# Two-layer hybrid SSD and stick-breaking attention model with paged cache

A Trainium2 kernel in Tile, and a series of changes to it. Each change is traced through the code, then its result is given.

The kernel runs two layers over 592 token columns, each an FFN, a mixer and a second FFN, with activations held feature-major in SBUF. `gemm` streams weights by DMA, splits them into high and low parts, takes activations already split the same way, and accumulates three matmuls per block in PSUM pairs of tag "g". The mixer joins a chunked state-space scan over `CHUNKS` with stick-breaking attention over gathered pages, the prompt and the new tokens. Tiles come from pools whose tags share slots; a slot passes to the next tile of its tag once every access to the old tile is done. The framework generates all semaphores from the reads and writes of each tile, and accesses of two engines to one PSUM bank are serialized.

## The inputs

The reference program's inputs, by name, type and shape:

~~~text
x_prompt: float32 [1, 512, 1024]
x_sample: float32 [8, 8, 1024]
cache_k: float32 [2, 160, 128, 8, 64]
cache_v: float32 [2, 160, 128, 8, 64]
state_ssm: float32 [2, 8, 8, 64, 64]
state_conv: float32 [2, 8, 3, 768]
page_table: int32 [8, 16]
meta_tokens: float32 [16, 1024]
norm_ffn1: float32 [2, 1024]
ffn1_w_gu: float32 [2, 1024, 5632]
ffn1_w_down: float32 [2, 2816, 1024]
norm_mix: float32 [2, 1024]
w_in: float32 [2, 1024, 2824]
conv_w: float32 [2, 4, 768]
conv_b: float32 [2, 768]
dt_bias: float32 [2, 8]
A_log: float32 [2, 8]
D_skip: float32 [2, 8]
ssd_norm: float32 [2, 512]
q_norm: float32 [2, 64]
k_norm: float32 [2, 64]
sb_bias: float32 [2, 8]
sb_out_norm: float32 [2, 512]
w_out: float32 [2, 1024, 1024]
norm_ffn2: float32 [2, 1024]
ffn2_w_gu: float32 [2, 1024, 5632]
ffn2_w_down: float32 [2, 2816, 1024]
~~~

## The kernel

This version passes the check below. Parts that the changes do not touch are left out, as marked.

~~~python
from contextlib import ExitStack
import numpy as np
import concourse.bass as bass
import concourse.tile as tile
from concourse import mybir
F32 = mybir.dt.float32
F32R = mybir.dt.float32r
BF16 = mybir.dt.bfloat16
I32 = mybir.dt.int32
AF = mybir.ActivationFunctionType
ALU = mybir.AluOpType
PSUM = bass.MemoryType.PSUM
DRAM = bass.MemoryType.DRAM
D = 1024
KD = 8
DFF = 2816
NTOK = 592
NPHYS = 160
BIG = -30000.0
CHUNKS = [(0, 16), (16, 128), (144, 128), (272, 128), (400, 128), (528, 64)]
def const_arrays():
    p = np.arange(128)
# ... lines 23 to 79 left out
def pack(d):
    off, o = {}, 0
    for k, v in d.items():
        off[k] = (o, v.shape[1])
        o += v.shape[1]
    return off, np.ascontiguousarray(np.concatenate(list(d.values()), 1))
class Kern:
    def __init__(self, tc, ctx, I, O, CA, CM):
        self.tc, self.nc, self.I, self.O = tc, tc.nc, I, O
        self.CA, self.CM = CA, CM
        pool = lambda name, bufs, **kw: ctx.enter_context(tc.tile_pool(name=name, bufs=bufs, **kw))
# ... lines 91 to 103 left out
    def cst(self, shape, name, dt=F32):
        return self.cp.tile(shape, dt, name=name)
    def act(self, name, shape=None, dt=F32):
        return self.ap.tile(shape or [128, NTOK], dt, name=name, tag="a")
    def tmp(self, name, shape=None, dt=F32):
        return self.tp.tile(shape or [128, 620], dt, name=name, tag="t")
    XTAGS = ["dec", "dec", "hx", "hx", "e2", "xd", "xe", "yt"]
    def hidden(self, name):
        self.nh = (getattr(self, "nh", 0) + 1) % 16
        if self.nh < 2:
            return self.kv.tile([128, NTOK], F32R, name=name, tag="kn")
        return self.ap.tile([128, NTOK], F32R, name=name, tag="a")
    def ssd(self, name, shape, tag=None):
        tag = tag or name
        return self.xp.tile(shape, F32, name=name, tag=tag, bufs=self.XTAGS.count(tag))
    def xtiles(self):
        self.X = [self.xp.tile([128, NTOK], F32, name=f"x{k}", tag=t, bufs=self.XTAGS.count(t))
                  for k, t in enumerate(self.XTAGS)]
    def half(self, name, dt=F32R, shape=None):
        return self.hp_.tile(shape or [128, NTOK], dt, name=name, tag="xh")
    def att(self, name, shape=None):
        return self.pp.tile(shape or [128, 528], F32, name=name, tag="p")
    def small(self, name, shape, dt=F32, bufs=None):
        return self.sm.tile(shape, dt, name=name, tag=name, bufs=bufs)
    def bank(self, name, shape=None):
        return self.pg.tile(shape or [128, 512], F32, name=name, tag="g")
    def pair(self, name):
        return [self.bank(f"{name}{h}") for h in range(2)]
    def own(self, tag, shape):
        return self.pq.tile(shape, F32, name=tag, tag=tag)
    def mis(self, shape, name="mis"):
        return self.pm.tile(shape, F32, name=name, tag="pm")
    def cols(self, c0, n):
        self.c0, self.n = c0, n
        self.c1 = c0 + 2 * n
    def hv(self, t):
        return t[:, self.c0:self.c1].rearrange("p (a n) -> p a n", a=2)
    def each(self, ps, t):
        tv = self.hv(t)
        return [(ps[h][:, 0:self.n], tv[:, h, :]) for h in range(2)]
    def times_r(self, ps, t, P=128):
        tv, rv = self.hv(t), self.hv(self.R)
        for h in range(2):
            self.nc.vector.tensor_tensor(tv[0:P, h, :], ps[h][0:P, 0:self.n], rv[0:P, h, :], ALU.mult)
# ... lines 148 to 263 left out
    def pcl(self, nm, l, k):
        c, per = self.pcol[nm]
        c += l * per + k
        return self.par[:, c:c + 1]
# ... lines 268 to 308 left out
    def split_f(self, src, k):
        nc = self.nc
        a, b = self.c0, self.c1
        self.XH[k], self.XL[k] = self.half("mh"), self.half("ml")
        nc.scalar.activation(self.XH[k][:, a:b], src[:, a:b], AF.Copy)
        nc.vector.tensor_tensor(self.XL[k][:, a:b], src[:, a:b], self.XH[k][:, a:b].bitcast(F32), ALU.subtract)
# ... lines 315 to 330 left out
    def rsqrt(self, out, v):
        nc = self.nc
        nc.scalar.activation(out, v, AF.Sqrt)
        nc.vector.reciprocal(out, out)
        nc.vector.tensor_tensor(v, v, out, ALU.mult)
        nc.vector.scalar_tensor_tensor(v, v, -0.5, out, ALU.mult, ALU.mult)
        nc.vector.scalar_tensor_tensor(out, v, 1.5, out, ALU.add, ALU.mult)
    def norm_end(self):
# ... lines 339 to 347 left out
        R = self.cp.tile([128, NTOK], F32, name="R", tag="R")
        self.rsqrt(R[:, a:b], rv[:, a:b])
        self.R = R
    def raw(self, src, r0, nk, c0, ncol):
        t = self.wp.tile([128, 4, 256], F32, name="raw", tag="raw")
        self.nc.sync.dma_start(t[:, 0:nk, 0:ncol],
                               src[r0:r0 + nk * 128, c0:c0 + ncol].rearrange("(k p) c -> p k c", p=128))
        return t
    def split(self, t, nk, j):
        nc = self.nc
        hi = self.wp.tile([128, 4, 128], F32R, name="whi", tag="whi")
        lo = self.wp.tile([128, 4, 128], F32R, name="wlo", tag="wlo")
# ... lines 360 to 362 left out
        return hi, lo
    def mm3(self, ps, hi, lo, nk, XH, XL, first, last):
        nc = self.nc
        for h in range(2):
            for k in range(nk):
                for i, (w, x) in enumerate(((hi, XH[k]), (hi, XL[k]), (lo, XH[k]))):
                    nc.tensor.matmul(ps[h][:, 0:self.n], w[:, k, :], self.hv(x)[:, h, :],
                                     start=(first and k == 0 and i == 0),
                                     stop=(last and k == nk - 1 and i == 2))
    def gemm(self, src, r0, nk, c0, XH, XL, done, wide=2):
        kcs = []
        k = 0
        while k < nk:
            n = min(4, nk - k)
            kcs.append((k, n))
            k += n
        raws = {}
        def part(k, n, m, ps):
            if k not in raws:
                raws[k] = self.raw(src, r0 + k * 128, n, c0, wide * 128)
            hi, lo = self.split(raws[k], n, m)
            self.mm3(ps, hi, lo, n, XH[k:], XL[k:], k == 0, k + n == nk)
        for m in range(wide):
            ps = self.pair("g")
            for k, n in kcs:
                part(k, n, m, ps)
            done(m, ps)
    def ffn(self, wgu, wdn, after):
        nc = self.nc
        a, b = self.c0, self.c1
        R = self.R
        XH, XL = list(self.XH), list(self.XL)
        for j0, nj in ((0, 8), (8, 8), (16, 6)):
            HH, HL, gs = [], [], []
            def gate(m, ps):
                g = self.tmp("gs")
                self.times_r(ps, g)
                nc.scalar.activation(g[:, a:b], g[:, a:b], AF.Silu)
                gs.append(g)
            def up(m, ps):
                u = self.tmp("us")
                self.times_r(ps, u)
                nc.vector.tensor_tensor(u[:, a:b], u[:, a:b], gs.pop(0)[:, a:b], ALU.mult)
                hh, hl = self.hidden("hh"), self.hidden("hl")
                nc.scalar.activation(hh[:, a:b], u[:, a:b], AF.Copy)
                nc.vector.tensor_tensor(hl[:, a:b], u[:, a:b], hh[:, a:b].bitcast(F32), ALU.subtract)
                HH.append(hh)
                HL.append(hl)
            for p in range(nj // 2):
                c = (j0 + 2 * p) * 128
                self.gemm(wgu, 0, 8, c, XH, XL, gate)
                self.gemm(wgu, 0, 8, DFF + c, XH, XL, up)
            for mp in range(4):
                def down(mi, ps):
                    x = self.X[2 * mp + mi]
                    for p, v in self.each(ps, x):
                        nc.vector.scalar_tensor_tensor(v, p, 0.5, v, ALU.mult, ALU.add)
                    if j0 == 16:
                        after(2 * mp + mi)
                self.gemm(wdn, j0 * 128, nj, mp * 256, HH, HL, down)
    def mixer(self, l):
        nc, I, O = self.nc, self.I, self.O
        win = I["w_in"][l]
        R = self.R
        XH, XL = list(self.XH), list(self.XL)
        spill = self.dr.tile([KD, 128, NTOK], F32, name=f"spill{l}")
        for k in range(KD):
            nc.sync.dma_start(spill[k], self.X[k])
        self.l = l
        q = self.headed(win, 1288, "q_norm", "q")
        self.past_prepare(q)
        self.past()
        self.conv(win)
        self.dts(win)
        k = self.headed(win, 1800, "k_norm", "k")
        self.k_out(k)
        self.scan()
        self.gates(win, XH, XL)
        self.values(win)
        OT = q
        self.prompt_tail(q, k)
        self.new_keys(q, k)
        self.prompt_attn(q, k, OT)
        for m in range(4):
            nc.gpsimd.tensor_copy(OT[m][:, 512:528], self.tail[:, m, :])
            nc.gpsimd.tensor_copy(OT[m][:, 528:592], self.oP[:, m, :])
        if l == 1:
            self.cols(16, 288)
# ... lines 451 to 456 left out
        MH, ML = list(self.XH), list(self.XL)
        for half in range(2):
            for mp in range(4):
                def odone(mi, ps):
                    m = 2 * mp + mi
                    x = self.X[m]
                    for p, v in self.each(ps, x):
                        nc.vector.tensor_tensor(v, p, v, ALU.add)
                    if half:
                        self.norm_tile(m, "norm_ffn2", l)
                self.gemm(wo, half * 512, 4, mp * 256, MH[4 * half:], ML[4 * half:], odone)
        self.norm_end()
    def headed(self, win, c0, gain, nm):
        nc, R, l = self.nc, self.R, self.l
        T = []
        ss = self.mis([64, 296], "ss")
        def done(m, ps):
            t = self.act(nm)
            self.times_r(ps, t)
            s = self.tmp("hsq")
            nc.scalar.activation(s[:, self.c0:self.c1], t[:, self.c0:self.c1], AF.Square)
            sv = self.hv(s)
            i = len(T)
            for h in range(2):
                nc.tensor.matmul(ss[32 * h:32 * h + 32, 0:self.n], self.c_qsel[:, 32 * i:32 * i + 32], sv[:, h, :],
                                 start=(i == 0), stop=(i == 3))
            T.append(t)
        for p in range(2):
            self.gemm(win, 0, 8, c0 + p * 256, self.XH, self.XL, done)
        r = self.tmp("hr", [64, 296])
        v = self.tmp("hv", [64, 296])
        nc.scalar.activation(v[:, 0:self.n], ss[:, 0:self.n], AF.Identity, scale=1.0 / 64, bias=self.eps[0:64])
        self.rsqrt(r[:, 0:self.n], v[:, 0:self.n])
        g = self.pcl(gain, l, 0)
        for m in range(4):
            ps = self.pair("hb")
            for h in range(2):
                nc.tensor.matmul(ps[h][:, 0:self.n], self.c_hb[32 * h:32 * h + 32, m * 128:(m + 1) * 128],
                                 r[32 * h:32 * h + 32, 0:self.n], start=True, stop=True)
            for p, v2 in self.each(ps, T[m]):
                nc.vector.scalar_tensor_tensor(v2, v2, g, p, ALU.mult, ALU.mult)
        return T
    def tok_major(self, tiles, c, n, out):
        nc = self.nc
        ps = self.mis([128, 512], "tm")
        for m in range(4):
            nc.tensor.transpose(ps[0:n, m * 128:(m + 1) * 128], tiles[m][:, c:c + n], self.ident)
        nc.scalar.activation(out[0:n, :], ps[0:n, :], AF.Copy)
    def kv_dst(self, nm, b):
        if b < 5:
            n = 128 if b < 4 else 16
            return self.O[nm + "_prompt"][self.l, 0, b * 128:b * 128 + n].rearrange("t h d -> t (h d)"), b * 128, n
        return self.O[nm + "_sample"][self.l].rearrange("b t h d -> (b t) (h d)"), 528, 64
    def k_out(self, k):
        for b in range(6):
            dst, c, n = self.kv_dst("k", b)
            t = self.tmp("ko", [128, 512])
            self.tok_major(k, c, n, t)
            self.nc.sync.dma_start(dst, t[0:n, :])
    def values(self, win):
        nc, R = self.nc, self.R
        vt = []
        def done(m, ps):
            t = self.tmp("vt")
            self.times_r(ps, t)
            vt.append(t)
        for p in range(2):
            self.gemm(win, 0, 8, 2312 + p * 256, self.XH, self.XL, done)
        self.V = []
        for b in range(6):
            dst, c, n = self.kv_dst("v", b)
            t = self.half("vk", F32, [128, 512])
            self.tok_major(vt, c, n, t)
            nc.sync.dma_start(dst, t[0:n, :])
            self.V.append(t)
    def conv(self, win):
        nc, R, l, I, O = self.nc, self.R, self.l, self.I, self.O
        cs = self.small("cs", [128, 6, 24], bufs=1)
        sc = I["state_conv"][l].rearrange("b t c -> (b t) c")
        ps = self.mis([128, 6, 24], "csp")
        for h in range(2):
            t = self.tmp("cst", [24, 384])
            nc.sync.dma_start(t, sc[:, h * 384:(h + 1) * 384])
            for j in range(3):
                nc.tensor.transpose(ps[:, 3 * h + j, :], t[:, j * 128:(j + 1) * 128], self.ident[0:24, 0:24])
        nc.vector.tensor_copy(cs, ps)
        co = self.small("co", [128, 6, 27], bufs=1)
        self.XC = []
        def done(m, ps):
            j = len(self.XC)
            u = self.tmp("u")
            nc.gpsimd.memset(u[:, 0:3], 0.0)
            us = u[:, 531:619].rearrange("p (s c) -> p s c", c=11)
            nc.vector.tensor_tensor(u[:, 3:299], ps[0][:, 0:296], R[:, 0:296], ALU.mult)
            nc.vector.tensor_tensor(u[:, 299:531], ps[1][:, 0:232], R[:, 296:528], ALU.mult)
            nc.vector.tensor_tensor(us[:, :, 3:11], ps[1][:, 232:296].rearrange("p (s c) -> p s c", c=8),
                                    R[:, 528:592].rearrange("p (s c) -> p s c", c=8), ALU.mult)
            nc.gpsimd.tensor_copy(us[:, :, 0:3], cs[:, j, :].rearrange("p (s c) -> p s c", c=3))
            nc.gpsimd.tensor_copy(co[:, j, 0:3], u[:, 528:531])
            nc.gpsimd.tensor_copy(co[:, j, 3:27].rearrange("p (s c) -> p s c", c=3), us[:, :, 8:11])
            acc = self.tmp("cacc")
            w = [self.pcl("conv_w", l, t * 6 + j) for t in range(4)]
            nc.scalar.activation(acc[:, 0:616], u[:, 0:616], AF.Identity, scale=w[0], bias=self.pcl("conv_b", l, j))
            for t in range(1, 4):
                nc.vector.scalar_tensor_tensor(acc[:, 0:616], u[:, t:t + 616], w[t], acc[:, 0:616], ALU.mult, ALU.add)
            nc.scalar.activation(u[:, 0:616], acc[:, 0:616], AF.Sigmoid)
            xc = self.act("xc")
            nc.vector.tensor_tensor(xc[:, 0:528], acc[:, 0:528], u[:, 0:528], ALU.mult)
            av = acc[:, 531:619].rearrange("p (s c) -> p s c", c=11)[:, :, 0:8]
            uv = u[:, 531:619].rearrange("p (s c) -> p s c", c=11)[:, :, 0:8]
            nc.vector.tensor_tensor(xc[:, 528:592].rearrange("p (s c) -> p s c", c=8), av, uv, ALU.mult)
            self.XC.append(xc)
        for p in range(3):
            self.gemm(win, 0, 8, 512 + p * 256, self.XH, self.XL, done)
        ps = self.pair("cop")
        for j in range(6):
            nc.tensor.transpose(ps[j // 3][0:27, (j % 3) * 128:(j % 3) * 128 + 128], co[:, j, :], self.ident)
        for h in range(2):
            t = self.tmp("cot", [27, 384])
            nc.vector.tensor_copy(t, ps[h][0:27, 0:384])
            nc.sync.dma_start(O["conv_prompt"][l, 0][:, h * 384:(h + 1) * 384], t[0:3, :])
            nc.sync.dma_start(O["conv_sample"][l].rearrange("b t c -> (b t) c")[:, h * 384:(h + 1) * 384], t[3:27, :])
    def dts(self, win):
        nc, R, l = self.nc, self.R, self.l
        rw = self.small("dtr", [128, 8, 8], bufs=1)
        nc.sync.dma_start(rw, win[:, 1280:1288].rearrange("(k p) c -> p k c", p=128))
        wt = []
        for h in range(2):
            t = self.wp.tile([128, 4, 128], F32R, name="whi", tag="whi")
            nc.gpsimd.memset(t.bitcast(F32), 0.0)
            s = rw[:, 4 * h:4 * h + 4, :]
            nc.scalar.activation(t[:, :, 0:8], s, AF.Copy)
            nc.vector.tensor_tensor(t[:, :, 32:40], s, t[:, :, 0:8].bitcast(F32), ALU.subtract)
            wt.append(t)
        ps = self.pair("dtp")
        for k in range(KD):
            for i, x in enumerate((self.XH[k], self.XL[k])):
                for h in range(2):
                    nc.tensor.matmul(ps[h][:, 0:self.n], wt[k // 4][:, k % 4, :], self.hv(x)[:, h, :],
                                     start=(k == 0 and i == 0), stop=(k == 7 and i == 1))
        df = self.tmp("df")
        self.times_r(ps, df, 64)
        pt = self.mis([128, 6, 8], "dtt")
        nc.vector.memset(pt, 0.0)
        for c, (t0, L) in enumerate(CHUNKS):
            nc.tensor.matmul(pt[0:L, c, :], df[0:64, t0:t0 + L], self.c_dsel[0:64, :], start=True, stop=True)
        sm = lambda n: self.small(n, [128, 6, 8], bufs=1)
        x, e, t, t2, p, self.dt, self.dA = (sm(n) for n in ("dx", "de", "dtn", "dt2", "dp", "dtv", "dA"))
        bc = lambda a: a.unsqueeze(1).to_broadcast([128, 6, 8])
        nc.vector.tensor_tensor(x, pt, bc(self.hp[:, l * 8:l * 8 + 8]), ALU.add)
        nc.vector.scalar_tensor_tensor(e, x, -1.0, x, ALU.mult, ALU.max)
        nc.scalar.activation(e, e, AF.Exp, scale=-1.0)
        nc.vector.tensor_scalar(t, e, 2.0, None, ALU.add)
        nc.vector.reciprocal(t, t)
        nc.vector.tensor_tensor(t, t, e, ALU.mult)
        nc.vector.tensor_tensor(t2, t, t, ALU.mult)
        nc.vector.tensor_scalar(p, t2, 1.0 / 15, None, ALU.mult)
        for c in (13, 11, 9, 7, 5, 3):
            nc.vector.scalar_tensor_tensor(p, p, 1.0 / c, t2, ALU.add, ALU.mult)
        nc.vector.scalar_tensor_tensor(p, p, 1.0, t, ALU.add, ALU.mult)
        nc.vector.tensor_scalar(x, x, 0.0, None, ALU.max)
        nc.vector.scalar_tensor_tensor(self.dt, p, 2.0, x, ALU.mult, ALU.add)
        nc.vector.tensor_tensor(self.dA, self.dt, bc(self.nA[:, l * 8:l * 8 + 8]), ALU.mult)
    def scan(self):
        nc, l, I, O = self.nc, self.l, self.I, self.O
        hT = self.small("hT", [128, 256], bufs=1)
        for c, (t0, L) in enumerate(CHUNKS):
            self.chunk(c, t0, L, hT)
            if c == 4:
                ps = self.mis([128, 2, 128], "hps")
                for b in range(2):
                    nc.tensor.transpose(ps[:, b, :], hT[:, b * 128:(b + 1) * 128], self.ident)
                ho = self.tmp("ho", [128, 2, 128])
                nc.vector.tensor_copy(ho, ps)
                dst = O["ssm_prompt"][l, 0].rearrange("(g b a) p n -> a p b g n", g=2, b=2)
                for a in range(2):
                    for b in range(2):
                        nc.sync.dma_start(dst[a, :, b], ho[64 * a:64 * a + 64, b, :].rearrange("p (g n) -> p g n", g=2))
    def chunk(self, c, t0, L, hT):
        nc, l, I, O = self.nc, self.l, self.I, self.O
        XC = self.XC
        smp = c == 5
        tri = self.c_tri8[0:64, :] if smp else self.c_tri[0:L, 0:L]
        msk = self.m_n8d[0:64, :] if smp else self.m_nd[0:L, 0:L]
        dA = self.dA[0:L, c, :]
        dt = self.dt[0:L, c, :]
        pc = self.mis([128, 16], "pc")
        nc.tensor.matmul(pc[0:L, 0:8], tri, dA, start=True, stop=True)
        if smp:
            nc.tensor.matmul(pc[0:L, 8:16], self.c_one8[0:64, :], dA, start=True, stop=True)
        else:
            nc.tensor.matmul(pc[:, 8:16], self.c_ones[0:L, :], dA, start=True, stop=True)
        csn = self.small("csn", [128, 8])
        te = self.small("te", [128, 8])
        nc.vector.tensor_scalar(csn[0:L], pc[0:L, 0:8], -1.0, None, ALU.mult)
        nc.vector.tensor_tensor(te[0:L], pc[0:L, 8:16], csn[0:L], ALU.add)
        nc.scalar.activation(te[0:L], te[0:L], AF.Exp)
        if not smp:
            cd = self.small("cd", [128, 8])
            nc.scalar.activation(cd, pc[:, 8:16], AF.Exp)
        pt = self.mis([8, 128], "pct")
        nc.tensor.matmul(pt[:, 0:L], dA, tri, start=True, stop=True)
        cst = self.small("cst8", [8, 128], bufs=1)
        nc.vector.tensor_copy(cst[:, 0:L], pt[:, 0:L])
        E2 = self.ssd("e2", [128, 4, 128])
        if c > 0:
            pe = self.bank("pe", [128, 4, 128])
            for j in range(4):
                nc.tensor.matmul(pe[:, j, 0:L], self.c_hb[0:8, j * 128:(j + 1) * 128], cst[:, 0:L], start=True, stop=True)
            nc.scalar.activation(E2[:, :, 0:L], pe[:, :, 0:L], AF.Exp)
        dec = []
        for g in range(2):
            pd = self.mis([128, 4, L], "pd")
            nc.tensor.matmul(pd[0:L], self.m_id[0:L, 0:L], msk.unsqueeze(1).to_broadcast([L, 4, L]), start=True, stop=False)
            for h in range(4):
                nc.tensor.matmul(pd[0:L, h, :], dA[:, 4 * g + h:4 * g + h + 1].to_broadcast([L, L]), tri,
                                 start=False, stop=(h == 3))
            d = self.ssd("dec", [128, 4, L])
            for h in range(4):
                nc.scalar.activation(d[0:L, h, :], pd[0:L, h, :], AF.Exp, bias=csn[0:L, 4 * g + h:4 * g + h + 1])
            dec.append(d)
        cb = self.Cbd[0]
        for g in range(2):
            nc.gpsimd.tensor_copy(cb[64 * g:64 * g + 64, g, 0:L], XC[5][64 * g:64 * g + 64, t0:t0 + L])
        pS = self.mis([128, 2, L], "pS")
        nc.tensor.matmul(pS[0:L], XC[4][:, t0:t0 + L], cb[:, :, 0:L], start=True, stop=True)
        for g in range(2):
            nc.vector.tensor_tensor(dec[g][0:L], dec[g][0:L], pS[0:L, g, :].unsqueeze(1).to_broadcast([L, 4, L]), ALU.mult)
        px = self.mis([128, 8, 64], "px")
        for j in range(4):
            nc.tensor.transpose(px[0:L, 2 * j:2 * j + 2, :].rearrange("p a d -> p (a d)"), XC[j][:, t0:t0 + L], self.ident)
        xd = self.ssd("xd", [128, 8, 64])
        nc.vector.tensor_tensor(xd[0:L], px[0:L], dt.unsqueeze(2).to_broadcast([L, 8, 64]), ALU.mult)
        xe = self.ssd("xe", [128, 8, 64])
        nc.vector.tensor_tensor(xe[0:L], xd[0:L], te[0:L].unsqueeze(2).to_broadcast([L, 8, 64]), ALU.mult)
        pB = self.mis([128, 128], "pB")
        nc.tensor.transpose(pB[0:L, :], XC[4][:, t0:t0 + L], self.ident)
        bt = self.small("bt", [128, 128], bufs=1)
        nc.vector.tensor_copy(bt[0:L], pB[0:L])
        pY = self.bank("pY", [128, 4, 128])
        for h in range(8):
            nc.tensor.matmul(pY[64 * (h % 2):64 * (h % 2) + 64, h // 2, 0:L], xd[0:L, h, :],
                             dec[h // 4][0:L, h % 4, :], start=True, stop=True)
        if c > 0:
            pO = self.mis([128, 2, 2, 128], "pO")
            if smp:
                self.sample_state(pO, cb, E2, bt, xe)
            else:
                for b in range(2):
                    nc.tensor.matmul(pO[:, b, :, 0:L], hT[:, b * 128:(b + 1) * 128], cb[:, :, 0:L], start=True, stop=True)
            yt = self.ssd("yt", [128, 4, 128])
            yv = yt.rearrange("p (g b) t -> p g b t", g=2)[:, :, :, 0:L]
            nc.vector.tensor_tensor(yv, pO[:, :, :, 0:L].rearrange("p b g t -> p g b t"),
                                    E2.rearrange("p (g b) t -> p g b t", g=2)[:, :, :, 0:L], ALU.mult)
            nc.vector.tensor_tensor(yt[:, :, 0:L], yt[:, :, 0:L], pY[:, :, 0:L], ALU.add)
        else:
            yt = pY
        if not smp:
            pt2 = self.mis([128, 256], "pst")
            for g in range(2):
                nc.tensor.matmul(pt2[64 * g:64 * g + 64, :], bt[0:L, 64 * g:64 * g + 64],
                                 xe[0:L, 4 * g:4 * g + 4, :].rearrange("p h d -> p (h d)"), start=True, stop=True)
            if c == 0:
                nc.vector.tensor_copy(hT, pt2)
            else:
                for g in range(2):
                    hg = hT[64 * g:64 * g + 64, :].rearrange("p (h d) -> p h d", h=4)
                    nc.vector.tensor_tensor(hg, hg, cd[64 * g:64 * g + 64, 4 * g:4 * g + 4].unsqueeze(2).to_broadcast([64, 4, 64]), ALU.mult)
                nc.vector.tensor_tensor(hT, hT, pt2, ALU.add)
        for j in range(4):
# ... lines 727 to 762 left out
    def normed(self, tiles, groups, gains, inv, k0):
# ... lines 764 to 774 left out
        P = 64 * len(groups)
# ... lines 776 to 779 left out
        for g, grp in enumerate(groups):
# ... lines 781 to 784 left out
            for m in grp:
# ... lines 786 to 788 left out
                self.split_f(t, k0 + m)
    def gates(self, win, XH, XL):
        nc = self.nc
        a, b = self.c0, self.c1
        done_ = [0]
        def done(m, ps):
            y = self.XC[done_[0]]
            done_[0] += 1
            z, s = self.tmp("z"), self.tmp("zsg")
            self.times_r(ps, z)
            nc.scalar.activation(s[:, a:b], z[:, a:b], AF.Sigmoid)
            nc.vector.tensor_tensor(z[:, a:b], z[:, a:b], s[:, a:b], ALU.mult)
            nc.vector.tensor_tensor(y[:, a:b], y[:, a:b], z[:, a:b], ALU.mult)
        for p in range(2):
            self.gemm(win, 0, 8, p * 256, XH, XL, done)
    def mix_ssd(self):
        self.normed(self.XC, [(0, 1), (2, 3)], lambda m: self.pcl("ssd_norm", self.l, m), 1.0 / 256, 0)
    def mix_sb(self, OT):
        self.normed(OT, [(0, 1, 2, 3)], lambda m: self.pcl("sb_out_norm", self.l, m), 1.0 / 512, 4)
    def sigmoids(self, be, st, z, bias, nbias):
        nc = self.nc
        nc.scalar.activation(be, z, AF.Sigmoid, scale=0.125, bias=bias)
        nc.scalar.activation(st, z, AF.Sigmoid, scale=-0.125, bias=nbias)
    def stay(self, st, rows, a, b):
        sv = st[0:rows, a + 1:b][:, ::-1]
        self.nc.vector.tensor_tensor_scan(sv, sv, self.zero[0:rows].to_broadcast([rows, b - a - 1]), 1.0, ALU.mult, ALU.add)
# ... lines 815 to 821 left out
    def head_blocks(self, q, k, OT, m, hp, blocks, i):
# ... lines 823 to 844 left out
        wt = self.kv.tile([128, 512], F32, name="wp", tag="wp", bufs=1)
# ... lines 846 to 852 left out
    def prompt_tail(self, q, k):
        nc, l, V = self.nc, self.l, self.V
        self.tail = self.small("tail", [128, 4, 16], bufs=1)
        for hp in range(2):
            r0 = 64 * hp
            z = self.pair("z4")
            for m in range(4):
                for sgm in range(2):
                    nc.tensor.matmul(z[sgm][32 * m:32 * m + 32, 0:264], q[m][r0:r0 + 64, 496:528],
                                     k[m][r0:r0 + 64, 264 * sgm:264 * sgm + 264], start=True, stop=(sgm == 0),
                                     skip_group_check=True)
            nc.tensor.matmul(z[1][:, 232:264], self.m_id, self.m_n4, start=False, stop=True, skip_group_check=True)
            c = 2 * l + hp
            be, st = self.att("be4"), self.att("st4")
            for sgm in range(2):
                v = slice(264 * sgm, 264 * sgm + 264)
                self.sigmoids(be[:, v], st[:, v], z[sgm][:, 0:264], self.bt4[:, c:c + 1], self.bt4[:, 4 + c:5 + c])
            self.stay(st, 128, 0, 528)
            nc.vector.tensor_tensor(be[:, 0:527], be[:, 0:527], st[:, 1:528], ALU.mult)
            for kb in range(4):
                nc.tensor.transpose(z[0][:, kb * 128:(kb + 1) * 128], be[:, kb * 128:(kb + 1) * 128], self.ident)
            nc.tensor.transpose(z[1][0:16, 0:128], be[:, 512:528], self.ident)
            wt = self.kv.tile([128, 512], F32, name="wp", tag="wp", bufs=1)
            nc.scalar.activation(wt, z[0], AF.Copy)
            w5 = self.small("w5", [16, 128], bufs=1)
            nc.scalar.activation(w5, z[1][0:16, 0:128], AF.Copy)
            po = z[1][:, 256:320].rearrange("p (m q) -> p m q", m=4)
            for m in range(4):
                h = 2 * m + hp
                for kb in range(5):
                    if kb < 4:
                        lh, rh = V[kb][:, h * 64:(h + 1) * 64], wt[:, kb * 128 + 32 * m + 16:kb * 128 + 32 * m + 32]
                    else:
                        lh, rh = V[4][0:16, h * 64:(h + 1) * 64], w5[:, 32 * m + 16:32 * m + 32]
                    nc.tensor.matmul(po[r0:r0 + 64, m, :], lh, rh, start=(kb == 0), stop=(kb == 4))
            nc.vector.tensor_copy(self.tail[r0:r0 + 64], po[r0:r0 + 64])
    def new_keys(self, q, k):
        nc, l = self.nc, self.l
        zs = self.ssd("zs", [64, 8, 64], "e2")
        zv = zs.rearrange("p (m a) k -> p a m k", a=2)
        bv = self.b8[0:64, 8 * l:8 * l + 8].rearrange("p (m a) -> p a m", a=2)
        for hp in range(2):
            z = self.bank("zn", [64, 4, 64])
            r0 = 64 * hp
            nc.tensor.matmul(z, self.m_id[r0:r0 + 64, r0:r0 + 64],
                             self.m_n8s[r0:r0 + 64, :].unsqueeze(1).to_broadcast([64, 4, 64]),
                             start=True, stop=False, skip_group_check=True)
            for m in range(4):
                nc.tensor.matmul(z[:, m, :], q[m][r0:r0 + 64, 528:592], k[m][r0:r0 + 64, 528:592],
                                 start=False, stop=(m == 3), skip_group_check=True)
            nc.vector.tensor_tensor(zv[:, hp], z, bv[:, hp].unsqueeze(2).to_broadcast([64, 4, 64]), ALU.add)
        be = self.ssd("ben", [64, 8, 64], "xd")
        st = self.ssd("stn", [64, 8, 64], "xe")
        nc.scalar.activation(be, zs, AF.Sigmoid, scale=0.125)
        nc.scalar.activation(st, zs, AF.Sigmoid, scale=-0.125)
        for h in range(8):
            sv = st[:, h, 1:64][:, ::-1]
            nc.vector.tensor_tensor_scan(sv, sv, self.zero[0:64].to_broadcast([64, 63]), 1.0, ALU.mult, ALU.add)
        nc.vector.tensor_tensor(be[:, :, 0:63], be[:, :, 0:63], st[:, :, 1:64], ALU.mult)
        tot = self.small("totn", [64, 8], bufs=1)
        nc.vector.tensor_tensor(tot, st[:, :, 0], st[:, :, 1], ALU.mult)
        tb = self.ssd("tb", [64, 8, 64], "yt")
        nc.vector.tensor_copy(tb, tot.unsqueeze(2).to_broadcast([64, 8, 64]))
        pt = self.bank("ptn", [128, 4, 64])
        for m in range(4):
            nc.tensor.matmul(pt[:, m, :], tb[:, 2 * m:2 * m + 2, :].rearrange("p a d -> p (a d)"), self.ident[0:64, 0:64],
                             start=True, stop=True)
        pw = self.bank("pwn", [64, 8, 64])
        for h in range(8):
            nc.tensor.transpose(pw[:, h, :], be[:, h, :], self.ident[0:64, 0:64])
        wt = self.kv.tile([128, 512], F32, name="wp", tag="wp", bufs=1)
        wv = wt[0:64, :].rearrange("p (h q) -> p h q", h=8)
        nc.scalar.activation(wv, pw, AF.Copy)
        po = self.bank("pon", [128, 4, 64])
        for h in range(8):
            nc.tensor.matmul(po[64 * (h % 2):64 * (h % 2) + 64, h // 2, :], self.V[5][0:64, h * 64:(h + 1) * 64],
                             wv[:, h, :], start=True, stop=True)
        t = self.oP
        nc.vector.tensor_tensor(t, t, pt, ALU.mult)
        nc.vector.tensor_tensor(t, t, po, ALU.add)
    def past_prepare(self, q):
        nc = self.nc
        self.rep = self.cp.tile([128, 4, 4, 64], F32, name="rep", tag="rep")
        for blk in range(4):
            ps = self.bank("rep", [128, 4, 64])
            for m in range(4):
                nc.tensor.matmul(ps[:, m], self.c_srep[32 * blk:32 * blk + 32, :], q[m][32 * blk:32 * blk + 32, 528:592],
                                 start=True, stop=True)
            nc.vector.tensor_copy(self.rep[:, blk], ps)
        self.oP = self.cp.tile([128, 4, 64], F32, name="oP", tag="oP")
    def past(self):
        for s in range(8):
            self.past_seq(s)
    def past_seq(self, s):
        nc, l = self.nc, self.l
        qbd = self.QBD[0]
        for a in range(4):
            nc.gpsimd.tensor_copy(qbd[32 * a:32 * a + 32, :, a, :].rearrange("p (b m) q -> p b m q", b=4),
                                  self.rep[32 * a:32 * a + 32, :, :, 8 * s:8 * s + 8])
        be = [self.kv.tile([128, 512], F32, name="pbe", tag="pb", bufs=4) for _ in range(2)]
        st = [self.kv.tile([128, 512], F32, name="pst", tag="pb", bufs=4) for _ in range(2)]
        for half in range(2):
            sc = self.own("sc", [128, 2, 256])
            for tb in range(2):
                kns = []
                for u in range(2):
                    kn = self.kv.tile([128, 1024], F32, name="kn", tag="kn")
                    i = 4 * half + 2 * tb + u
                    nc.gpsimd.indirect_dma_start(kn, None, self.kflat,
                                                 bass.IndirectOffsetOnAxis(ap=self.kidx[l][:, s, i:i + 1], axis=0))
                    kns.append(kn.rearrange("p (t c) -> p t c", t=2))
                for quad in range(2):
                    kt = self.kv.tile([128, 4, 8, 32], F32, name="kt", tag="kt")
                    for u in range(2):
                        nc.vector.transpose(kt[:, 2 * u:2 * u + 2].rearrange("p t h i -> p t (h i)"),
                                            kns[u][:, :, 256 * quad:256 * quad + 256])
                    for dh in range(2):
                        for i in range(4):
                            h = 4 * quad + i
                            hd = 4 * (2 * (h % 2) + dh) + h // 2
                            nc.tensor.matmul(sc[32 * i:32 * i + 32, quad, 128 * tb:128 * tb + 128],
                                             qbd[:, hd].rearrange("p a q -> p (a q)"), kt[:, :, 2 * i + dh, :],
                                             start=(dh == 0), stop=(dh == 1))
            for quad in range(2):
                c = 2 * l + quad
                f = lambda t: t.rearrange("p (i t) -> p i t", t=16)[:, :, 8 * half:8 * half + 8]
                self.sigmoids(f(be[quad]), f(st[quad]), sc[:, quad].rearrange("p (t i) -> p i t", t=8),
                              self.bq[:, c:c + 1], self.bq[:, 4 + c:5 + c])
        tot = self.small("tot", [128, 2])
        wts = []
        for quad in range(2):
            self.stay(st[quad], 128, 0, 512)
            nc.vector.tensor_tensor(be[quad][:, 0:511], be[quad][:, 0:511], st[quad][:, 1:512], ALU.mult)
            nc.vector.tensor_tensor(tot[:, quad:quad + 1], st[quad][:, 0:1], st[quad][:, 1:2], ALU.mult)
            pw = self.own("pw", [128, 4, 128])
            for cc in range(4):
                nc.tensor.transpose(pw[:, cc, :], be[quad][:, cc:512:4], self.ident)
            wt = self.kv.tile([128, 4, 16, 8], F32, name="wt", tag="wt")
            nc.scalar.activation(wt.rearrange("p a x q -> p x a q"),
                                 pw.rearrange("p c (h a q) -> p (c h) a q", h=4, a=4), AF.Copy)
            wts.append(wt)
        p1 = pw[0:2, 0, :]
        nc.tensor.transpose(p1, tot, self.ident)
        car = self.car[s % 2]
        tv = p1.rearrange("s (h a q) -> s a h q", h=4, a=4)
        nc.vector.tensor_copy(car[:, 2], tv[:, 3])
        nc.vector.tensor_tensor(car[:, 1], tv[:, 2], car[:, 2], ALU.mult)
        nc.vector.tensor_tensor(car[:, 0], tv[:, 1], car[:, 1], ALU.mult)
        p2 = pw[:, 1, 0:2]
        nc.tensor.transpose(p2, car.rearrange("s a h q -> s (a h q)"), self.ident[0:2, 0:2])
        cq = self.small("cq", [128, 2])
        nc.vector.tensor_copy(cq, p2)
        po = self.own("po", [128, 2, 256])
        for cc in range(4):
            vs = []
            for a in range(4):
                v = self.kv.tile([128, 512], F32, name="v", tag="v", bufs=6)
                i = s * 4 + a
                nc.gpsimd.indirect_dma_start(v, None, self.vflat,
                                             bass.IndirectOffsetOnAxis(ap=self.vidx[l][:, i, cc:cc + 1], axis=0))
                vs.append(v)
            for quad in range(2):
                for a in range(4):
                    nc.tensor.matmul(po[32 * a:32 * a + 32, quad, :], wts[quad][:, a, 4 * cc:4 * cc + 4].rearrange("p h q -> p (h q)"),
                                     vs[a][:, 256 * quad:256 * quad + 256], start=(cc == 0 and quad == 0),
                                     stop=(cc == 3 and quad == 1), skip_group_check=True)
        obs = []
        for quad in range(2):
            ob = self.small("ob", [128, 256], bufs=2)
            nc.vector.scalar_tensor_tensor(ob, po[:, quad], cq[:, quad:quad + 1], self.c_mko, ALU.mult, ALU.mult)
            obs.append(ob)
        pf = po[:, 0, 0:32].rearrange("p (m q) -> p m q", m=4)
        for quad in range(2):
            for i in range(2):
                nc.tensor.matmul(pf[:, 2 * quad + i, :], obs[quad][:, i * 128:(i + 1) * 128], self.c_sel8, start=True, stop=True)
        nc.vector.tensor_copy(self.oP[:, :, 8 * s:8 * s + 8], pf)
    def run(self):
        I = self.I
        self.setup()
        self.load_x()
        for l in range(2):
            if l == 0:
                for m in range(KD):
                    self.norm_tile(m, "norm_ffn1", 0)
                self.norm_end()
            self.ffn(I["ffn1_w_gu"][l], I["ffn1_w_down"][l], lambda m: self.norm_tile(m, "norm_mix", l))
            self.norm_end()
            self.mixer(l)
            if l == 0:
                self.ffn(I["ffn2_w_gu"][l], I["ffn2_w_down"][l], lambda m: self.norm_tile(m, "norm_ffn1", 1))
                self.norm_end()
            else:
                self.ffn(I["ffn2_w_gu"][l], I["ffn2_w_down"][l], lambda m: None)
        self.store_y()
_INS = ["x_prompt", "x_sample", "cache_k", "cache_v", "state_ssm", "state_conv", "page_table", "meta_tokens",
# ... lines 1048 to 1050 left out
_OUTS = [("y_prompt", (1, 512, 1024)), ("y_sample", (8, 8, 1024)), ("k_prompt", (2, 1, 528, 8, 64)),
# ... lines 1052 to 1054 left out
def build(nc, inputs):
    arrays, I, O = {}, {}, {}
    CA, CM = pack(const_arrays()), pack(mask_arrays())
    given = {k: np.ascontiguousarray(inputs[k]) for k in _INS}
    given["c_const"], given["c_mask"] = CA[1], CM[1]
    for name, a in given.items():
        arrays["in_" + name] = a
        I[name] = nc.dram_tensor("in_" + name, a.shape, mybir.dt.from_np(a.dtype), kind="ExternalInput").ap()
    for name, shape in _OUTS:
        O[name] = nc.dram_tensor("out_" + name, shape, F32, kind="ExternalOutput").ap()
# ... lines 1065 to 1076 left out
~~~

## The check

Each version is built for the chip and then run in the instruction-level simulator with its race detector on. The run must end, and the outputs must be finite and agree with the reference within bounds. A version can fail by a data race (a PSUM bank conflict among them), a semaphore race, a deadlock, NaN or inf, wrong values, a read of memory that it has not written, or a refusal by the build. The simulator fills memory that was never written with NaN and refuses most reads of bytes that still belong to an earlier tile. Tile gives a tile its slot at its first write; tiles of one tag take their slots in the order in which the code first writes them, while other ready work may be reordered; a deadlock over slots is found when the kernel is built.

## Change 1, to the kernel above

~~~diff
--- before.py
+++ after.py
@@ -991,14 +991,14 @@
             nc.scalar.activation(wt.rearrange("p a x q -> p x a q"),
                                  pw.rearrange("p c (h a q) -> p (c h) a q", h=4, a=4), AF.Copy)
             wts.append(wt)
-        p1 = pw[0:2, 0, :]
+        p1 = self.mis([2, 128], "p1")
         nc.tensor.transpose(p1, tot, self.ident)
         car = self.car[s % 2]
         tv = p1.rearrange("s (h a q) -> s a h q", h=4, a=4)
         nc.vector.tensor_copy(car[:, 2], tv[:, 3])
         nc.vector.tensor_tensor(car[:, 1], tv[:, 2], car[:, 2], ALU.mult)
         nc.vector.tensor_tensor(car[:, 0], tv[:, 1], car[:, 1], ALU.mult)
-        p2 = pw[:, 1, 0:2]
+        p2 = self.mis([128, 2], "p2")
         nc.tensor.transpose(p2, car.rearrange("s a h q -> s (a h q)"), self.ident[0:2, 0:2])
         cq = self.small("cq", [128, 2])
         nc.vector.tensor_copy(cq, p2)
@@ -1016,15 +1016,12 @@
                     nc.tensor.matmul(po[32 * a:32 * a + 32, quad, :], wts[quad][:, a, 4 * cc:4 * cc + 4].rearrange("p h q -> p (h q)"),
                                      vs[a][:, 256 * quad:256 * quad + 256], start=(cc == 0 and quad == 0),
                                      stop=(cc == 3 and quad == 1), skip_group_check=True)
-        obs = []
+        pf = self.mis([128, 4, 8], "pf")
         for quad in range(2):
-            ob = self.small("ob", [128, 256], bufs=2)
+            ob = self.small("ob", [128, 256], bufs=1)
             nc.vector.scalar_tensor_tensor(ob, po[:, quad], cq[:, quad:quad + 1], self.c_mko, ALU.mult, ALU.mult)
-            obs.append(ob)
-        pf = po[:, 0, 0:32].rearrange("p (m q) -> p m q", m=4)
-        for quad in range(2):
             for i in range(2):
-                nc.tensor.matmul(pf[:, 2 * quad + i, :], obs[quad][:, i * 128:(i + 1) * 128], self.c_sel8, start=True, stop=True)
+                nc.tensor.matmul(pf[:, 2 * quad + i, :], ob[:, i * 128:(i + 1) * 128], self.c_sel8, start=True, stop=True)
         nc.vector.tensor_copy(self.oP[:, :, 8 * s:8 * s + 8], pf)
     def run(self):
         I = self.I
~~~

The change moves `p1`, `p2` and `pf` from views of `pw` and `po` into tiles of their own from `mis`, and computes each `ob` and its matmuls in one loop with a single buffer. Two things are to be checked: whether `p1`, `p2` and `pf` each get a "pm" slot without a circular wait, and whether the second `ob` is written only after the first one's matmuls have read it.

Each call of `past_seq` first writes its "pm" tiles in the order `p1`, `p2`, `pf`. Three vector operations read `p1` and write `car`. The transpose into `p2` reads `car`, so it follows all three, and `nc.vector.tensor_copy(cq, p2)` is the only reader of `p2`. None of these reads needs a later "pm" tile.

`pf` takes its slot at its first matmul, not at the line that names it. That matmul needs `ob`, which needs `po` and `cq`; the last read of `pf` is the copy into `self.oP`. Every wait points at an earlier tile, so no circle closes.

`ob` has `bufs=1`. In the trip for `quad` 0 one vector operation writes its 256 columns, and two matmuls read 128 columns each. They need only `ob`, `self.c_sel8` and `pf`, nothing of `quad` 1. The slot is released after both, and only then is the second `ob` written. No later line of the call writes `po`, so `po[:, 1]` is intact for that second trip.

Verdict: it passes the check.

Result: the version passed the check.

## Change 2, to the kernel above

~~~diff
--- before.py
+++ after.py
@@ -583,7 +583,7 @@
         wt = []
         for h in range(2):
             t = self.wp.tile([128, 4, 128], F32R, name="whi", tag="whi")
-            nc.gpsimd.memset(t.bitcast(F32), 0.0)
+            nc.vector.memset(t.bitcast(F32), 0.0)
             s = rw[:, 4 * h:4 * h + 4, :]
             nc.scalar.activation(t[:, :, 0:8], s, AF.Copy)
             nc.vector.tensor_tensor(t[:, :, 32:40], s, t[:, :, 0:8].bitcast(F32), ALU.subtract)
@@ -626,7 +626,7 @@
                 ps = self.mis([128, 2, 128], "hps")
                 for b in range(2):
                     nc.tensor.transpose(ps[:, b, :], hT[:, b * 128:(b + 1) * 128], self.ident)
-                ho = self.tmp("ho", [128, 2, 128])
+                ho = self.ssd("ho", [128, 2, 128], "yt")
                 nc.vector.tensor_copy(ho, ps)
                 dst = O["ssm_prompt"][l, 0].rearrange("(g b a) p n -> a p b g n", g=2, b=2)
                 for a in range(2):
@@ -640,12 +640,13 @@
         msk = self.m_n8d[0:64, :] if smp else self.m_nd[0:L, 0:L]
         dA = self.dA[0:L, c, :]
         dt = self.dt[0:L, c, :]
-        pc = self.mis([128, 16], "pc")
+        pb = self.mis([128, 512], "pc")
+        pc, pt, pB = pb[:, 0:16], pb[0:8, 16:144], pb[:, 144:272]
         nc.tensor.matmul(pc[0:L, 0:8], tri, dA, start=True, stop=True)
         if smp:
             nc.tensor.matmul(pc[0:L, 8:16], self.c_one8[0:64, :], dA, start=True, stop=True)
         else:
-            nc.tensor.matmul(pc[:, 8:16], self.c_ones[0:L, :], dA, start=True, stop=True)
+            nc.tensor.matmul(pc[:, 8:16], self.c_ones[0:L].to_broadcast([L, 128]), dA, start=True, stop=True)
         csn = self.small("csn", [128, 8])
         te = self.small("te", [128, 8])
         nc.vector.tensor_scalar(csn[0:L], pc[0:L, 0:8], -1.0, None, ALU.mult)
@@ -654,7 +655,6 @@
         if not smp:
             cd = self.small("cd", [128, 8])
             nc.scalar.activation(cd, pc[:, 8:16], AF.Exp)
-        pt = self.mis([8, 128], "pct")
         nc.tensor.matmul(pt[:, 0:L], dA, tri, start=True, stop=True)
         cst = self.small("cst8", [8, 128], bufs=1)
         nc.vector.tensor_copy(cst[:, 0:L], pt[:, 0:L])
~~~

The change puts `pc` and `pt` in one `mis` tile `pb`, takes `ho` from the "yt" tag, moves a memset to the vector engine and broadcasts `c_ones` explicitly. Two things are to be checked: whether the `pt` matmul leaves the `pc` values intact for `csn`, `te` and `cd`, and whether `ho` holds the "yt" slot only between the last read of one `yt` and the next chunk's first write.

`pc` covers columns 0 to 15 of `pb` and `pt` covers columns 16 to 143 on partitions 0 to 7. Both `pc` groups and the `pt` matmul are single matmuls with `start=True, stop=True`. The Trainium skill's page "PSUM — Partial Sum Buffer" says such a start clears written bits over bank and quadrant, not data, and no sum is open here. The reads for `csn`, `te` and `cd` stand before the `pt` matmul, and accesses to one bank are serialized, so the values survive. The view `pB` is rebound by `pB = self.mis([128, 128], "pB")` before use.

"yt" occurs once in `XTAGS`, so it has one slot. `yt` is a local of `chunk`, and `ho` is written after `self.chunk(c, t0, L, hT)` returns with `c` equal to 4. Its first write waits for the accesses to that `yt`, which need nothing of `ho`. Four stores read `ho`; they need nothing from chunk 5, whose `yt` waits for them.

The removed line took 128 columns from `c_ones`, so the broadcast to `[L, 128]` yields the same ones. The vector memset still precedes both partial writes of `t`.

Verdict: it passes the check.

Result: the version passed the check.

## Change 3, on top of change 2

~~~diff
--- before.py
+++ after.py
@@ -646,7 +646,7 @@
         if smp:
             nc.tensor.matmul(pc[0:L, 8:16], self.c_one8[0:64, :], dA, start=True, stop=True)
         else:
-            nc.tensor.matmul(pc[:, 8:16], self.c_ones[0:L].to_broadcast([L, 128]), dA, start=True, stop=True)
+            nc.tensor.matmul(pc[:, 8:16], self.c_ones[0:L, :], dA, start=True, stop=True)
         csn = self.small("csn", [128, 8])
         te = self.small("te", [128, 8])
         nc.vector.tensor_scalar(csn[0:L], pc[0:L, 0:8], -1.0, None, ALU.mult)
@@ -660,7 +660,7 @@
         nc.vector.tensor_copy(cst[:, 0:L], pt[:, 0:L])
         E2 = self.ssd("e2", [128, 4, 128])
         if c > 0:
-            pe = self.bank("pe", [128, 4, 128])
+            pe = self.mis([128, 4, 128], "pe")
             for j in range(4):
                 nc.tensor.matmul(pe[:, j, 0:L], self.c_hb[0:8, j * 128:(j + 1) * 128], cst[:, 0:L], start=True, stop=True)
             nc.scalar.activation(E2[:, :, 0:L], pe[:, :, 0:L], AF.Exp)
~~~

The change passes `c_ones[0:L, :]` directly to its matmul and takes `pe` from `mis` instead of `bank`. Two things are to be checked: whether `pe` can get a "pm" slot without waiting for a read that itself depends on `pe`, and whether `c_ones[0:L, :]` supplies the L by 128 ones that fill every partition of `pc[:, 8:16]`.

In `chunk` the "pm" tile before `pe` is `pb`, whose last read is `nc.vector.tensor_copy(cst[:, 0:L], pt[:, 0:L])`. The four `pe` matmuls read `cst`, so that copy is already complete when they start, and the release of `pb` needs nothing of `pe`.

The only reader of `pe` is the `Exp` activation into `E2`, under "e2" with one slot. The earlier `E2` is last read by the multiply of the previous chunk's `pO`, a "pm" tile first written before this `pe`; chunk 0 never writes its `E2` and so takes no slot, and chunk 1 takes the slot from `self.X[4]`, which `mixer` has stored to `spill`. `pd` comes after `pe` and is not needed by that activation. Every wait points backwards. `pe` is 4 by 128 fp32 values, 2048 bytes, one bank.

`self.c_ones[0:L, :]` is the stationary operand: L partitions to sum over and one column for each output partition. The kernel printed at the top has this same line with the output `pc[:, 8:16]`, so the constant has 128 columns. Broadcasting to `[L, 128]` names the same shape. All 128 partitions are written before `cd` reads `pc[:, 8:16]`.

Verdict: it passes the check.

Result: the version passed the check.

## Change 4, to the kernel above

~~~diff
--- before.py
+++ after.py
@@ -469,23 +469,23 @@
     def headed(self, win, c0, gain, nm):
         nc, R, l = self.nc, self.R, self.l
         T = []
-        ss = self.mis([64, 296], "ss")
         def done(m, ps):
             t = self.act(nm)
             self.times_r(ps, t)
+            T.append(t)
+        for p in range(2):
+            self.gemm(win, 0, 8, c0 + p * 256, self.XH, self.XL, done)
+        ss = self.bank("ss")
+        for i, t in enumerate(T):
             s = self.tmp("hsq")
             nc.scalar.activation(s[:, self.c0:self.c1], t[:, self.c0:self.c1], AF.Square)
             sv = self.hv(s)
-            i = len(T)
             for h in range(2):
                 nc.tensor.matmul(ss[32 * h:32 * h + 32, 0:self.n], self.c_qsel[:, 32 * i:32 * i + 32], sv[:, h, :],
                                  start=(i == 0), stop=(i == 3))
-            T.append(t)
-        for p in range(2):
-            self.gemm(win, 0, 8, c0 + p * 256, self.XH, self.XL, done)
         r = self.tmp("hr", [64, 296])
         v = self.tmp("hv", [64, 296])
-        nc.scalar.activation(v[:, 0:self.n], ss[:, 0:self.n], AF.Identity, scale=1.0 / 64, bias=self.eps[0:64])
+        nc.scalar.activation(v[:, 0:self.n], ss[0:64, 0:self.n], AF.Identity, scale=1.0 / 64, bias=self.eps[0:64])
         self.rsqrt(r[:, 0:self.n], v[:, 0:self.n])
         g = self.pcl(gain, l, 0)
         for m in range(4):
~~~

The change makes `headed` finish both gemms before it squares the tiles of `T` and accumulates them, and takes `ss` from `bank` instead of `mis`. Two things are to be checked: whether `ss` and the later `hb` pairs get "g" slots without a circular wait, and whether each half of `ss` accumulates all four tiles between its start and stop with nothing clearing its partial sum.

Under "g" the order in `headed` is the four gemm pairs, `ss`, then four `hb` pairs. Each gemm pair is freed when `times_r` has moved it into a tile of `T`, which needs nothing of `ss`. The eight `ss` matmuls read `hsq` tiles made from `T`, and each `hsq` is free after its two matmuls. The one reader of `ss` is the `Identity` activation into `v`. The `hb` matmuls need `r`, which `rsqrt` computes from `v`, so that read never waits for an `hb` bank. No circle closes.

Each `ss` matmul takes 32 columns of `self.c_qsel`, so half `h` covers exactly partitions 32h to 32h+31, one quadrant. `start` is set only for `i` 0 and `stop` only for `i` 3. The Trainium skill's page "PSUM — Partial Sum Buffer" limits a start's clearing to the bank and the quadrants written, and calls groups in different quadrants independent. The start of half 1 thus leaves half 0 alone. `done` appends four tiles in order, so `enumerate(T)` gives `i` 0 to 3, and `ss` holds its bank until `v` is written.

Verdict: it passes the check.

Result: the version passed the check.

## Change 5, on top of change 1

~~~diff
--- before.py
+++ after.py
@@ -991,14 +991,14 @@
             nc.scalar.activation(wt.rearrange("p a x q -> p x a q"),
                                  pw.rearrange("p c (h a q) -> p (c h) a q", h=4, a=4), AF.Copy)
             wts.append(wt)
-        p1 = self.mis([2, 128], "p1")
+        p1 = pw[0:2, 0, :]
         nc.tensor.transpose(p1, tot, self.ident)
         car = self.car[s % 2]
         tv = p1.rearrange("s (h a q) -> s a h q", h=4, a=4)
         nc.vector.tensor_copy(car[:, 2], tv[:, 3])
         nc.vector.tensor_tensor(car[:, 1], tv[:, 2], car[:, 2], ALU.mult)
         nc.vector.tensor_tensor(car[:, 0], tv[:, 1], car[:, 1], ALU.mult)
-        p2 = self.mis([128, 2], "p2")
+        p2 = pw[:, 1, 0:2]
         nc.tensor.transpose(p2, car.rearrange("s a h q -> s (a h q)"), self.ident[0:2, 0:2])
         cq = self.small("cq", [128, 2])
         nc.vector.tensor_copy(cq, p2)
~~~

The change makes `p1` and `p2` views of the last `pw` tile again, while `pf` stays in `mis` and `ob` keeps one buffer. Two things are to be checked: whether the transposes into `p1` and `p2` run only after the activation into the second `wt` has read `pw`, and whether that `pw` slot stays held until the `car` and `cq` reads are done.

After the `quad` loop `pw` names the tile of `quad` 1. Its last access inside the loop is the activation that reads the whole tile into the second `wt`. The transposes into `pw[0:2, 0, :]` and `pw[:, 1, 0:2]` come later in the code and write bytes that this activation reads, so the write-after-read dependence holds both back. The overwritten weights are already in `wts[1]`. `p1` occupies columns 0 to 127 and `p2` columns 128 and 129, so the two views are disjoint. The second transpose reads `car`, which the three vector operations on `tv` have written by then.

A view's accesses belong to its tile, so the `pw` slot is released only after the three operations on `tv` and `nc.vector.tensor_copy(cq, p2)`. These need `car`, `cq` and the two transposes, and none needs a later `pw`. The next `pw` in that slot is first written in the following sequence and waits for them.

`pf` is then the only "pm" tile of the call. Its matmuls read each `ob` in the trip that writes it, so its single buffer is free before the second.

Verdict: it passes the check.

Result: the version passed the check.
